# A change to a kernel

A Trainium2 kernel in Tile for eight cores. Each change is traced through the code before it is run; then its result is given, and at the end why.

## The inputs

From the reference program:

~~~python
D_MODEL = 1024
BATCH = 1
SEQ = 1024
DEPTH = 1
HEAD_DIM = D_MODEL // 16
ATTN_HEADS = 8
ATTN_KV_HEADS = 2
ATTN_GROUP = ATTN_HEADS // ATTN_KV_HEADS
ATTN_WIDTH = ATTN_HEADS * HEAD_DIM
KV_WIDTH = ATTN_KV_HEADS * HEAD_DIM
WINDOW = 128
BLOCK = 128
ROPE_THETA = 10000.0
POOL_WINDOWS = (2, 4, 8, 16)
POOL_GROUPS = 4
POOL_WIDTH = D_MODEL - ATTN_WIDTH
POOL_CH = POOL_WIDTH // POOL_GROUPS
MIX_WIDTH = ATTN_WIDTH + POOL_WIDTH
IN_WIDTH = ATTN_WIDTH + 2 * KV_WIDTH + POOL_WIDTH
PEER_HEADS = 8
PEER_N_KEYS = 128
PEER_N_EXPERTS = PEER_N_KEYS * PEER_N_KEYS
PEER_TOPK = 16
PEER_QDIM = 256
PEER_HALF = PEER_QDIM // 2
PEER_CHUNK = 128
DEEPNORM_ALPHA = (2.0 * DEPTH) ** 0.25
DEEPNORM_BETA = (8.0 * DEPTH) ** -0.25
LN_EPS = 1e-5
kernel_name = "hybrid_swa_sink_pool_peer_deepnorm_adaln"
_drawn_inputs = setup_float32
def setup_float32(seed: int = 0) -> dict:
    key = jax.random.key(0)
    ks = jax.random.split(key, 20)
    def nrm(k, shape, s):
        return jax.random.normal(k, shape, jnp.float32) * s
    col_scale = jnp.concatenate([
        jnp.ones((ATTN_WIDTH + KV_WIDTH,), jnp.float32),
        jnp.full((KV_WIDTH + POOL_WIDTH,), DEEPNORM_BETA, jnp.float32)])
    return {
        "x": nrm(ks[0], (BATCH, SEQ, D_MODEL), 1.0),
        "c": nrm(ks[1], (BATCH, D_MODEL), 1.0),
        "w_ada": nrm(ks[2], (DEPTH, D_MODEL, 6 * D_MODEL), 0.1 * D_MODEL ** -0.5),
        "b_ada": nrm(ks[3], (DEPTH, 6 * D_MODEL), 0.02),
        "w_in": nrm(ks[4], (DEPTH, D_MODEL, IN_WIDTH), D_MODEL ** -0.5) * col_scale,
        "attn_sinks": nrm(ks[5], (DEPTH, ATTN_HEADS), 1.0),
        "w_pool": nrm(ks[6], (DEPTH, POOL_GROUPS, POOL_CH, POOL_CH), POOL_CH ** -0.5),
        "pool_scale": 1.0 + nrm(ks[7], (DEPTH, POOL_WIDTH), 0.02),
        "w_out": nrm(ks[8], (DEPTH, MIX_WIDTH, D_MODEL), DEEPNORM_BETA * MIX_WIDTH ** -0.5),
        "ln1_g": 1.0 + nrm(ks[9], (DEPTH, D_MODEL), 0.02),
        "ln1_b": nrm(ks[10], (DEPTH, D_MODEL), 0.02),
        "w_pq": nrm(ks[11], (DEPTH, D_MODEL, PEER_HEADS * PEER_QDIM), D_MODEL ** -0.5),
        "peer_k1": nrm(ks[12], (DEPTH, PEER_N_KEYS, PEER_HALF), PEER_HALF ** -0.5),
        "peer_k2": nrm(ks[13], (DEPTH, PEER_N_KEYS, PEER_HALF), PEER_HALF ** -0.5),
        "peer_u": nrm(ks[14], (DEPTH, PEER_N_EXPERTS, D_MODEL), D_MODEL ** -0.5),
        "peer_v": nrm(ks[15], (DEPTH, PEER_N_EXPERTS, D_MODEL), DEEPNORM_BETA),
        "ln2_g": 1.0 + nrm(ks[16], (DEPTH, D_MODEL), 0.02),
        "ln2_b": nrm(ks[17], (DEPTH, D_MODEL), 0.02),
    }
def setup_float32(seed=0):
    import zlib
    import numpy as np
    out = dict(_drawn_inputs(seed))
    spreads = {}
    factors = {'attn_sinks': 8.0, 'pool_scale': 3.447, 'ln2_g': 2.86, 'ln2_b': 2.874}
    for name, (base, spread) in spreads.items():
        noise = np.random.default_rng([zlib.crc32(name.encode()), seed]).standard_normal(out[name].shape)
        drawn = base * np.exp(spread * noise) if base else spread * noise
        out[name] = __import__('jax').numpy.asarray(drawn.astype(out[name].dtype))
    for name, factor in factors.items():
        out[name] = (out[name] * factor).astype(out[name].dtype)
    return out
def setup_inputs():
    return {k: jnp.asarray(v).astype(jnp.bfloat16) for k, v in setup_float32(0).items()}
~~~

## The kernel

This version passes the check below. Lines that stand in the diff are not repeated here, as marked.

~~~python
import ml_dtypes
import numpy as np
import concourse.bass as bass
from concourse import mybir
BF = mybir.dt.bfloat16
HF = mybir.dt.float16
F32 = mybir.dt.float32
U16 = mybir.dt.uint16
ALU = mybir.AluOpType
ACTF = mybir.ActivationFunctionType
AX = mybir.AxisListType
GROUPS = [list(range(8))]
ALL = ("core_a", "core_b", "hbm")
ALPHA = 2.0 ** 0.25
EPS = 1e-5
NEG = -3.0e38
CAND = [(0, 1, 16), (1, 1, 8), (2, 2, 5), (4, 4, 3), (8, 8, 1)]
NCAND = sum(a * b for _, a, b in CAND)
def input_shard_spec():
    return {
        "w_ada": (None, None, ALL),
        "b_ada": (None, ALL),
        "peer_u": (None, ALL, None),
        "peer_v": (None, ALL, None),
    }
def _constants():
    ident = np.eye(128, dtype=np.float32)
    iota = np.broadcast_to(np.arange(128, dtype=np.float32), (128, 128))
    sel = np.zeros((2, 128, 32), np.float32)
    for i in range(2):
# ... lines 31 to 39 stand in the diff
        s = np.arange(256)[None, :]
        rel = q + 128 - s
        valid = (rel >= 0) & (rel < 128) & ((core > 0) | (s >= 128))
        cb[core, :, 0:256] = np.where(valid, 0.0, -1e30)
        for g, w in enumerate((2, 4, 8, 16)):
            for kb in range(2):
                src = np.arange(128)[:, None] + (kb - 1) * 128
                t = np.arange(128)[None, :]
                pos_t = t + core * 128
                cnt = np.minimum(pos_t + 1, w).astype(np.float32)
                inside = (src <= t) & (src > t - w) & (src + core * 128 >= 0)
                band = np.where(inside, 1.0 / cnt, 0.0) - (src == t)
                o = 256 + (g * 2 + kb) * 128
                cb[core, :, o : o + 128] = band
        cb[core, :, 1280:1408] = ident
# ... lines 55 to 60 stand in the diff
        cf[core, :, 0:256] = np.cos(ang)
        cf[core, :, 256:512] = np.sin(ang) * sign
        cf[core, :, 512:640] = ident
    return cb.astype(ml_dtypes.bfloat16), cf
def kernel(tc, ins, outs):
    nc = tc.nc
# ... lines 67 to 76 stand in the diff
        nc.allow_low_precision("bf16 operands with fp32 accumulation"),
        tc.sbuf_pool(name="big", bufs=1) as big,
        tc.sbuf_pool(name="keep", bufs=1) as keep,
        tc.psum_pool(name="ps", bufs=1) as ps,
    ):
        def at(off, shape, dt, name):
            return big.tile(shape, dt, name=name, offset=off)
        def pg():
            return ps.tile([128, 512], F32, name="pg", tag="pg", bufs=4)
        def ph():
            return ps.tile([128, 512], F32, name="ph", tag="ph", bufs=2)
# ... lines 88 to 94 stand in the diff
        o = VR
        cf = at(o, [128, 640], F32, "cf"); o += 2560
        xo = at(o, [128, 1024], BF, "xo"); o += 2048
        xp = at(o, [128, 1024], BF, "xp"); o += 2048
# ... lines 99 to 122 stand in the diff
        nc.sync.dma_start(out=vrows[16:20], in_=ins["pool_scale"][0].rearrange("(a b) -> a b", a=4))
        nc.sync.dma_start(out=sink_[:], in_=ins["attn_sinks"][0:1, :].to_broadcast((128, 8)))
        nc.sync.dma_start(out=w_pool[:], in_=ins["w_pool"][0].rearrange("g c e -> c g e"))
        nc.sync.dma_start(out=kk[:, 0], in_=ins["peer_k1"][0])
# ... lines 127 to 140 stand in the diff
        nc.gpsimd.tensor_copy(out=identh[:], in_=ident)
        one = keep.tile([1, 128], HF, name="one")
        nc.vector.memset(one[:], 1.0)
        mhalf = keep.tile([128, 1], F32, name="mhalf")
        nc.gpsimd.memset(mhalf[:], -0.5)
        nc.scalar.preload_act_table_set("natural_log_exp_and_others")
        pt = ptr()
        nc.tensor.transpose(pt[:, 0:8], c_rows[:], ident[0:8, 0:8])
        cT = keep.tile([128, 8], F32, name="cT")
        sc = keep.tile([128, 8], HF, name="sc")
        ec = keep.tile([128, 8], F32, name="ec")
        nc.vector.tensor_copy(out=cT[:], in_=pt[:, 0:8])
        nc.scalar.activation(ec[:], cT[:], ACTF.Exp, scale=-1.0)
        nc.vector.tensor_scalar(out=ec[:], in0=ec[:], scalar1=1.0, scalar2=None, op0=ALU.add)
        nc.vector.reciprocal(ec[:], ec[:])
        nc.vector.tensor_tensor(out=sc[:], in0=cT[:], in1=ec[:], op=ALU.mult)
        mod_mine = keep.tile([1, 768], HF, name="mod_mine")
        for n0, nn in ((0, 512), (512, 256)):
            pm = pg()
            for a in range(8):
                nc.tensor.matmul(pm[0:1, 0:nn], lhsT=sc[:, a : a + 1], rhs=w_ada[:, a, n0 : n0 + nn],
                                 start=(a == 0), stop=(a == 7))
            nc.vector.tensor_tensor(out=mod_mine[:, n0 : n0 + nn], in0=pm[0:1, 0:nn], in1=b_row[:, n0 : n0 + nn], op=ALU.add)
        with tc.collective(replica_groups=GROUPS, shared_outs=[mod_all[:]], sems=1, stream="mod") as cc:
            (recv,) = cc.sems
            inc = cc.remote_dma_broadcast_einops(mod_all[:], mod_mine[:], remote_sem=recv, repeat="R p f -> S p R f")
            cc.wait_inc(recv, inc, acquire=[mod_all[:]])
        mod_row = mod_all[:].rearrange("p r f -> p (r f)")
        xT_at = o
        xT = at(o, [128, 8, 256], HF, "xT"); o += 4096
        hT = at(o, [128, 8, 256], HF, "hT"); o += 4096
        for b, src in enumerate((xp, xo)):
            pt = ptr()
# ... lines 174 to 188 stand in the diff
        nc.vector.tensor_copy(out=vT[:], in_=pt[:, 0:20])
        kT = keep.tile([128, 2, 128], BF, name="kT")
        pt = ptr()
        for i in range(2):
            nc.tensor.transpose(pt[:, i * 128 : (i + 1) * 128], kk[:, i], ident)
        nc.vector.tensor_copy(out=kT[:], in_=pt[:, 0:256].rearrange("p (i k) -> p i k", i=2))
        nc.vector.tensor_copy(out=identf[:], in_=cf[:, 512:640])
        modT = keep.tile([128, 4, 8], F32, name="modT")
        pm = pg()
        for k, base in enumerate((0, 1024, 3072, 4096)):
            for a in range(8):
                nc.tensor.matmul(pm[:, k * 8 + a : k * 8 + a + 1], lhsT=mod_row[0:1, base + a * 128 : base + (a + 1) * 128],
                                 rhs=one[0:1, 0:1], start=True, stop=True)
        pmv = pm[:, 0:32].rearrange("p (k a) -> p k a", k=4)
        nc.vector.tensor_copy(out=modT[:, 0:4:2], in_=pmv[:, 0:4:2])
        nc.vector.tensor_scalar(out=modT[:, 1:4:2], in0=pmv[:, 1:4:2], scalar1=1.0, scalar2=None, op0=ALU.add)
        for a in range(8):
            if a % 2 == 0:
                nc.vector.tensor_scalar(out=hT[:, a], in0=xT[:, a], scalar1=modT[:, 1, a : a + 1], scalar2=modT[:, 0, a : a + 1],
                                        op0=ALU.mult, op1=ALU.add)
            else:
                nc.scalar.activation(hT[:, a], xT[:, a], ACTF.Identity, bias=modT[:, 0, a : a + 1], scale=modT[:, 1, a : a + 1])
        cosb, sinb = cf[:, 0:256], cf[:, 256:512]
        qT = at(o, [128, 4, 128], HF, "qT"); o += 1024
        kTt = at(o, [128, 2, 256], HF, "kTt"); o += 1024
        ra = at(o, [128, 512], HF, "ra"); o += 1024
# ... lines 215 to 234 stand in the diff
        nc.vector.tensor_tensor(out=v4(ra[:]), in0=v4(pq[:]), in1=bc(cosb[:, 128:256], 4), op=ALU.mult)
# ... lines 236 to 242 stand in the diff
                nc.tensor.matmul(pv[:, 0:128], lhsT=hT[:, a, b * 128 : (b + 1) * 128], rhs=w_in[:, a, 640:768], start=(a == 0), stop=(a == 7))
            for a in range(8):
# ... lines 245 to 251 stand in the diff
        assert o <= WR
        mx = keep.tile([128, 8], F32, name="mx")
        nm = keep.tile([128, 8], F32, name="nm")
# ... lines 255 to 288 stand in the diff
        nc.vector.tensor_copy(out=mixT[:, 0:4], in_=v4(po[:]))
        pd = keep.tile([128, 4, 128], HF, name="pd")
        pw = ph()
        for g in range(4):
            for b in range(2):
                nc.tensor.matmul(pw[:, g * 128 : (g + 1) * 128], lhsT=pp[:, b, g * 128 : (g + 1) * 128],
                                 rhs=cb[:, 256 + (g * 2 + b) * 128 : 256 + (g * 2 + b + 1) * 128], start=(b == 0), stop=(b == 1))
        nc.scalar.copy(out=pd[:], in_=v4(pw[:]))
        py = ph()
# ... lines 298 to 312 stand in the diff
            pmx = pg()
            for m in range(8):
                nc.tensor.matmul(pmx[:], lhsT=mixT[:, m], rhs=w_out[:, m, n * 512 : (n + 1) * 512], start=(m == 0), stop=(m == 7))
            sl = slice(n * 512, (n + 1) * 512)
            nc.vector.tensor_tensor(out=zt[:, sl], in0=pmx[:], in1=g1b[:, sl], op=ALU.mult)
            nc.vector.scalar_tensor_tensor(out=z[:, sl], in0=xo[:, sl], scalar=ALPHA, in1=zt[:, sl], op0=ALU.mult, op1=ALU.add)
            nc.vector.bn_stats(out=st[:, n], in_=z[:, sl])
        nc.vector.bn_aggr(out=mv[:], in_=st[:].rearrange("p a b -> p (a b)"))
        nc.vector.tensor_scalar(out=mv[:, 1:2], in0=mv[:, 1:2], scalar1=EPS, scalar2=None, op0=ALU.add)
        nc.gpsimd.tensor_tensor(out=mv[:, 1:2], in0=mv[:, 1:2], in1=mhalf[:], op=ALU.pow)
        zn = keep.tile([128, 1024], HF, name="zn")
        A2 = keep.tile([128, 8], F32, name="A2")
        B2 = keep.tile([128, 8], F32, name="B2")
        nc.vector.tensor_tensor(out=A2[:], in0=vT[:, 0:8], in1=modT[:, 3], op=ALU.mult)
        nc.vector.tensor_tensor(out=B2[:], in0=vT[:, 8:16], in1=modT[:, 3], op=ALU.mult)
        nc.vector.tensor_tensor(out=B2[:], in0=B2[:], in1=modT[:, 2], op=ALU.add)
        h2 = keep.tile([128, 8, 128], HF, name="h2")
        h2all = at(HR, [128, 8, 8, 128], HF, "h2all")
# ... lines 331 to 337 stand in the diff
                if a % 2 == 0:
                    nc.vector.tensor_scalar(out=h2[:, aa], in0=pt[:, a * 128 : (a + 1) * 128], scalar1=A2[:, aa : aa + 1],
                                            scalar2=B2[:, aa : aa + 1], op0=ALU.mult, op1=ALU.add)
                else:
                    nc.scalar.activation(h2[:, aa], pt[:, a * 128 : (a + 1) * 128], ACTF.Identity, bias=B2[:, aa : aa + 1], scale=A2[:, aa : aa + 1])
        with tc.collective(replica_groups=GROUPS, shared_outs=[h2all[:]], sems=1, stream="h2") as cc:
            (recv,) = cc.sems
# ... lines 345 to 363 stand in the diff
        cmb = at(o, [128, 8, NCAND], F32, "cmb"); o += 8 * NCAND * 4
        cm2 = at(o, [128, 8, NCAND], F32, "cm2"); o += 8 * NCAND * 4
        c16 = at(o, [128, 8, 16], F32, "c16"); o += 512
        ex = at(o, [128, 8, 16], F32, "ex"); o += 512
        rows = at(o, [128, 3, 8, 16], F32, "rows"); o += 1536
        sm = at(o, [128, 4, 8], F32, "sm"); o += 128
        wk = [at(o + 512 * i, [128, 128], F32, "wk%d" % i) for i in range(4)]; o += 2048
        k1T, k2T = kT[:, 0], kT[:, 1]
        for grp in range(4):
            pq4 = pg()
            for i in range(4):
                m = grp * 4 + i
                for a in range(8):
                    nc.tensor.matmul(pq4[:, i * 128 : (i + 1) * 128], lhsT=w_pq[:, a, m * 128 : (m + 1) * 128], rhs=h2[:, a],
                                     start=(a == 0), stop=(a == 7))
            pv4 = pq4[:].rearrange("p (h s t) -> p s h t", h=2, s=2)
            nc.scalar.copy(out=q1T[:, grp * 2 : grp * 2 + 2], in_=pv4[:, 0])
            nc.scalar.copy(out=q2T[:, :, grp * 2 : grp * 2 + 2].rearrange("p t h -> p h t"), in_=pv4[:, 1])
        for hg in range(4):
            psc = pg()
            for i in range(2):
                h = hg * 2 + i
                nc.tensor.matmul(psc[:, (2 * i) * 128 : (2 * i + 1) * 128], lhsT=q1T[:, h], rhs=k1T, start=True, stop=True)
                nc.tensor.matmul(psc[:, (2 * i + 1) * 128 : (2 * i + 2) * 128], lhsT=q2T[:, :, h], rhs=k2T, start=True, stop=True)
            for i in range(2):
                h = hg * 2 + i
                for half, vx in ((0, v1), (1, v2)):
                    sc_ = psc[:, (2 * i + half) * 128 : (2 * i + half + 1) * 128]
                    w = wk[2 * (h % 2) + half]
                    nc.vector.max(out=vx[:, h, 0:8], in_=sc_)
                    nc.vector.match_replace(out=w[:], in_to_replace=vx[:, h, 0:8], in_values=sc_, imm_value=NEG)
                    nc.vector.max(out=vx[:, h, 8:16], in_=w[:])
                    if half == 0:
                        nc.vector.max_index(out=i1[:, h, 0:8], in_max=vx[:, h, 0:8], in_values=sc_)
                        nc.vector.max_index(out=i1[:, h, 8:16], in_max=vx[:, h, 8:16], in_values=w[:])
        off = 0
        for i0, ni, nj in CAND:
            nc.vector.tensor_tensor(out=cmb[:, :, off : off + ni * nj].rearrange("p h (i j) -> p h i j", j=nj),
                                    in0=v1[:, :, i0 : i0 + ni].unsqueeze(3).to_broadcast((128, 8, ni, nj)),
                                    in1=v2[:, :, 0:nj].unsqueeze(2).to_broadcast((128, 8, ni, nj)), op=ALU.add)
            off += ni * nj
        for h in range(8):
            nc.vector.max(out=c16[:, h, 0:8], in_=cmb[:, h])
            nc.vector.match_replace(out=cm2[:, h], in_to_replace=c16[:, h, 0:8], in_values=cmb[:, h], imm_value=NEG)
            nc.vector.max(out=c16[:, h, 8:16], in_=cm2[:, h])
        b16 = lambda t: t.unsqueeze(2).to_broadcast((128, 8, 16))
        nc.vector.tensor_tensor(out=ex[:], in0=c16[:], in1=b16(c16[:, :, 0]), op=ALU.subtract)
        nc.scalar.activation(ex[:], ex[:], ACTF.Exp)
        nc.vector.tensor_reduce(out=sm[:, 0], in_=ex[:], axis=AX.X, op=ALU.add)
        nc.scalar.activation(sm[:, 0], sm[:, 0], ACTF.Ln)
        nc.vector.tensor_tensor(out=sm[:, 0], in0=sm[:, 0], in1=c16[:, :, 0], op=ALU.add)
        ab = at(o, [128, 2, 8, 2], F32, "ab"); o += 128
        for i, vx in enumerate((v1, v2)):
            nc.vector.scalar_tensor_tensor(out=ab[:, i], in0=vx[:, :, 0:16:15], scalar=-1.0, in1=vx[:, :, 0:16:15], op0=ALU.mult, op1=ALU.max)
        nc.vector.tensor_tensor(out=ab[:, 0], in0=ab[:, 0], in1=ab[:, 1], op=ALU.add)
        nc.vector.tensor_tensor(out=sm[:, 1], in0=ab[:, 0, :, 0], in1=ab[:, 0, :, 1], op=ALU.add)
        nc.vector.scalar_tensor_tensor(out=sm[:, 1], in0=sm[:, 1], scalar=-(2.0 ** -21), in1=c16[:, :, 15], op0=ALU.mult, op1=ALU.add)
        nc.vector.tensor_copy(out=rows[:, 0], in_=i1[:])
        nc.vector.tensor_tensor(out=rows[:, 1], in0=v1[:], in1=b16(sm[:, 0]), op=ALU.subtract)
        nc.vector.tensor_tensor(out=rows[:, 2], in0=b16(sm[:, 1]), in1=v1[:], op=ALU.subtract)
        i1T = keep.tile([128, 128], HF, name="i1T")
        biasT = keep.tile([128, 128], F32, name="biasT")
        thrT = keep.tile([128, 128], F32, name="thrT")
        prt = ptr(F32)
        for i in range(3):
            nc.tensor.transpose(prt[:, i * 128 : (i + 1) * 128], rows[:, i].rearrange("p h i -> p (h i)"), identf[:])
# ... lines 430 to 477 stand in the diff
        for j in range(4):
            part = at(UT + 8 * KB + (j % 2) * 4 * KB, [128, 2, 1024], HF, "part%d" % j)
            got = at(UT + 16 * KB + (j % 3) * 4 * KB, [128, 2, 1024], HF, "got%d" % j)
            for i in range(2):
                t0 = (2 * j + i) * 16
# ... lines 483 to 489 stand in the diff
                        nc.tensor.matmul(pox[:], lhsT=act[:, k].rearrange("p r t -> p (r t)"), rhs=vw[:, k, n * 512 : (n + 1) * 512],
                                         start=(k == 0), stop=(k == 15))
                nc.vector.tensor_copy(out=part[:, i, 0:512], in_=po0[:])
                nc.scalar.copy(out=part[:, i, 512:1024], in_=po1[:])
            with tc.collective(replica_groups=GROUPS, shared_outs=[got[:]], sems=1, stream="y%d" % (j % 2)) as cc:
                (recv,) = cc.sems
# ... lines 496 to 503 stand in the diff
                sl = slice(n * 512, (n + 1) * 512)
                pred = ph()
                for i in range(2):
                    nc.tensor.matmul(pred[pr, :], lhsT=cb[:, 1536 + 32 * i : 1568 + 32 * i], rhs=got[:, i, sl], start=(i == 0), stop=(i == 1),
                                     tile_position=(0, 32 * j))
                nc.vector.tensor_tensor(out=zf[pr, sl], in0=pred[pr, :], in1=g2b[pr, sl], op=ALU.mult)
                nc.vector.scalar_tensor_tensor(out=zf[pr, sl], in0=x1[pr, sl], scalar=ALPHA, in1=zf[pr, sl], op0=ALU.mult, op1=ALU.add)
                nc.vector.bn_stats(out=st2[pr, n], in_=zf[pr, sl])
            nc.vector.bn_aggr(out=mv2[pr], in_=st2[pr].rearrange("p a b -> p (a b)"))
            nc.vector.tensor_scalar(out=mv2[pr, 1:2], in0=mv2[pr, 1:2], scalar1=EPS, scalar2=None, op0=ALU.add)
            nc.gpsimd.tensor_tensor(out=mv2[pr, 1:2], in0=mv2[pr, 1:2], in1=mhalf[pr], op=ALU.pow)
# ... lines 515 to 521 stand in the diff
                cc.wait_inc(recv, inc, acquire=[allx[pr]])
            nc.sync.dma_start(out=out[0].rearrange("(r p) d -> p r d", r=8)[pr], in_=allx[pr])
~~~

## The check

Each version is built for the chip and then run in the instruction-level simulator with its race detector on. The run must end, and the outputs must be finite and agree with the reference within bounds. A version can fail by a data race, a semaphore race, a deadlock, NaN or inf, wrong values, a read of memory that it has not written, or a refusal by the build. The simulator fills memory that was never written with NaN and refuses most reads of bytes that still belong to an earlier tile. Tile gives a tile its slot at its first write; tiles of one tag take their slots in the order in which the code first writes them, while other ready work may be reordered; a deadlock over slots is found when the kernel is built.

## Change 1, to the kernel above

~~~diff
--- before.py
+++ after.py
@@ -31,9 +31,16 @@
         for r in range(8):
             for t in range(16):
                 sel[i, r * 16 + t, i * 16 + t] = 1.0
-    cb = np.zeros((8, 128, 256 + 1024 + 128 + 128 + 64), np.float32)
+    cb = np.zeros((8, 128, 256 + 1024 + 128 + 128 + 64 + 640), np.float32)
     cf = np.zeros((8, 128, 256 + 256 + 128), np.float32)
     q = np.arange(128)[:, None]
+    rot = np.zeros((5, 128, 128), np.float32)
+    for p in range(128):
+        for v in range(2):
+            e = p % 64
+            rot[v, v * 64 + e, p] = 1.0
+            rot[2 + v, v * 64 + (e + 32) % 64, p] = 1.0
+        rot[4, (p // 64) * 64 + (p % 64 + 32) % 64, p] = 1.0
     half = 32
     freqs = (np.float32(10000.0) ** (-np.arange(half, dtype=np.float32) / np.float32(half))).astype(np.float32)
     for core in range(8):
@@ -55,6 +62,7 @@
         cb[core, :, 1408:1536] = iota
         cb[core, :, 1536:1568] = sel[0]
         cb[core, :, 1568:1600] = sel[1]
+        cb[core, :, 1600:2240] = rot.transpose(1, 0, 2).reshape(128, 640)
         pos = np.maximum(np.arange(256) + (core - 1) * 128, 0).astype(np.float32)
         ang = pos[None, :] * np.tile(freqs, 4)[:, None]
         sign = np.where((np.arange(128) % 64) < 32, -1.0, 1.0)[:, None]
@@ -67,10 +75,9 @@
     out = outs[0]
     cb_np, cf_np = _constants()
     cb_d = nc.inline_tensor(cb_np, name="const_bf")
+    ident_d = nc.inline_tensor(np.eye(128, dtype=np.float32).astype(ml_dtypes.bfloat16), name="const_id")
     cf_d = nc.inline_tensor(cf_np, name="const_f32")
     x, c = ins["x"], ins["c"]
-    pid = nc.sync.partition_id()
-    prev = (pid + 7) % 8
     KB = 1024
     with (
         nc.allow_non_contiguous_dma(reason="small vectors and strided weights"),
@@ -88,7 +95,9 @@
         def ptr(dt=BF):
             return ps.tile([128, 512 if dt == F32 else 1024], dt, name="ptr", tag="ptr", bufs=2)
         UT, VR, WR, XR, YR, HR = 0, 32 * KB, 64 * KB, 96 * KB, 128 * KB, 160 * KB
-        cb = keep.tile([128, 1600], BF, name="cb")
+        cb = keep.tile([128, 2240], BF, name="cb")
+        ident_t = keep.tile([128, 128], BF, name="ident_t")
+        ident_ = ident_t[:]
         c_rows = keep.tile([8, 128], BF, name="c_rows")
         vrows = keep.tile([20, 128], BF, name="vrows")
         sink_ = keep.tile([128, 8], BF, name="sink")
@@ -99,24 +108,24 @@
         w_ada = at(XR, [128, 8, 768], BF, "w_ada")
         w_in = at(XR + 12 * KB, [128, 8, 1280], BF, "w_in")
         w_out = at(XR + 32 * KB, [128, 8, 1024], BF, "w_out")
-        w_sw = at(XR + 48 * KB, [128, 8, 512], BF, "w_sw")
-        w_kd = at(XR + 56 * KB, [128, 8, 2, 2, 2, 64], BF, "w_kd")
         mod_all = at(HR, [1, 8, 768], HF, "mod_all")
         w_pool = at(HR + 12 * KB, [128, 4, 128], BF, "w_pool")
         b_row = at(HR + 13 * KB, [1, 768], BF, "b_row")
         kk = at(HR + 15 * KB, [128, 2, 128], BF, "kk")
-        w_pq = at(WR, [128, 8, 2048], BF, "w_pq")
-        nc.sync.dma_start(out=c_rows[:], in_=c[0].rearrange("(a b) -> a b", a=8))
-        nc.sync.dma_start(out=cb[:], in_=cb_d[bass.ds(pid, 1)].rearrange("o p n -> (o p) n"))
+        nc.scalar.dma_start(out=c_rows[:], in_=c[0].rearrange("(a b) -> a b", a=8))
         wa = ins["w_ada"][0].rearrange("(a p) n -> p a n", p=128)
         nc.sync.dma_start(out=w_ada[:, 0:4], in_=wa[:, 0:4])
         nc.sync.dma_start(out=w_ada[:, 4:8], in_=wa[:, 4:8])
-        nc.sync.dma_start(out=b_row[:], in_=ins["b_ada"][:, :])
+        nc.scalar.dma_start(out=b_row[:], in_=ins["b_ada"][:, :])
+        nc.scalar.dma_start(out=ident_, in_=ident_d[:, :])
+        pid = nc.sync.partition_id()
+        prev = (pid + 7) % 8
         nc.sync.dma_start(out=xo[:], in_=x[0, bass.ds(pid * 128, 128), :])
         nc.sync.dma_start(out=xp[:], in_=x[0, bass.ds(prev * 128, 128), :])
         wi = ins["w_in"][0].rearrange("(a p) n -> p a n", p=128)
         nc.sync.dma_start(out=w_in[:, 0:4], in_=wi[:, 0:4])
         nc.sync.dma_start(out=w_in[:, 4:8], in_=wi[:, 4:8])
+        nc.sync.dma_start(out=cb[:], in_=cb_d[bass.ds(pid, 1)].rearrange("o p n -> (o p) n"))
         nc.sync.dma_start(out=cf[:], in_=cf_d[bass.ds(pid, 1)].rearrange("o p n -> (o p) n"))
         nc.sync.dma_start(out=vrows[0:8], in_=ins["ln1_g"][0].rearrange("(a b) -> a b", a=8))
         nc.sync.dma_start(out=vrows[8:16], in_=ins["ln1_b"][0].rearrange("(a b) -> a b", a=8))
@@ -127,14 +136,18 @@
         nc.sync.dma_start(out=kk[:, 1], in_=ins["peer_k2"][0])
         wo = ins["w_out"][0]
         nc.sync.dma_start(out=w_out[:], in_=wo.rearrange("(a p) n -> p a n", p=128))
-        wq = ins["w_pq"][0].rearrange("(a p) n -> p a n", p=128)
+        un = at(WR, [128, 16, 1024], BF, "un")
+        usrc = ins["peer_u"][0].rearrange("(k p) n -> p k n", p=128)
         for i in range(4):
-            nc.sync.dma_start(out=w_pq[:, 2 * i : 2 * i + 2], in_=wq[:, 2 * i : 2 * i + 2])
+            nc.sync.dma_start(out=un[:, 4 * i : 4 * i + 4], in_=usrc[:, 4 * i : 4 * i + 4])
         sink_s = keep.tile([128, 8], F32, name="sink_s")
         sink = sink_s[:]
         nc.vector.tensor_copy(out=sink.rearrange("p (g k) -> p g k", g=2), in_=sink_[:].rearrange("p (k g) -> p g k", g=2))
+        nsink_s = keep.tile([128, 8], F32, name="nsink_s")
+        nsink = nsink_s[:]
+        nc.vector.tensor_scalar(out=nsink, in0=sink, scalar1=-1.0, scalar2=None, op0=ALU.mult)
         mask = cb[:, 0:256]
-        ident = cb[:, 1280:1408]
+        ident = ident_
         iota = cb[:, 1408:1536]
         identf = keep.tile([128, 128], F32, name="identf")
         identh = keep.tile([128, 128], HF, name="identh")
@@ -174,15 +187,6 @@
             for a in range(8):
                 nc.tensor.transpose(pt[:, a * 128 : (a + 1) * 128], src[:, a * 128 : (a + 1) * 128], ident)
             nc.vector.tensor_copy(out=xT[:, :, b * 128 : (b + 1) * 128], in_=pt[:].rearrange("p (a t) -> p a t", a=8))
-        wqk = w_in[:, :, 0:640].rearrange("p a (h s e) -> p a h s e", s=2, e=32)
-        wsv = w_sw[:].rearrange("p a (h s e) -> p a h s e", s=2, e=32)
-        wk_ = w_in[:, :, 512:640].rearrange("p a (v e) -> p a v e", v=2)
-        for u in range(2):
-            nc.vector.tensor_copy(out=w_kd[:, :, 0, :, u], in_=wk_)
-            for s in range(2):
-                nc.gpsimd.tensor_copy(out=w_kd[:, :, 1, :, u, 32 * s : 32 * s + 32], in_=wk_[:, :, :, 32 - 32 * s : 64 - 32 * s])
-        for s in range(2):
-            nc.vector.tensor_copy(out=wsv[:, :, :, s], in_=wqk[:, :, 0:8, 1 - s])
         vT = keep.tile([128, 20], F32, name="vT")
         pt = ptr()
         nc.tensor.transpose(pt[:, 0:20], vrows[:], ident[0:20, 0:20])
@@ -215,20 +219,28 @@
         rb = at(o, [128, 512], HF, "rb"); o += 1024
         rc = at(o, [128, 512], HF, "rc"); o += 1024
         rd = at(o, [128, 512], HF, "rd"); o += 1024
-        pk, pks, pq, pqs = pg(), pg(), pg(), pg()
-        for w, pkx in ((0, pk), (1, pks)):
-            for v in range(2):
-                for a in range(8):
-                    nc.tensor.matmul(pkx[:, v * 256 : (v + 1) * 256], lhsT=w_kd[:, a, w, v].rearrange("p u e -> p (u e)"), rhs=hT[:, a],
-                                     start=(a == 0), stop=(a == 7))
-        for w, pqx in ((w_in, pq), (w_sw, pqs)):
-            for j in range(4):
-                for a in range(8):
-                    nc.tensor.matmul(pqx[:, j * 128 : (j + 1) * 128], lhsT=w[:, a, j * 128 : (j + 1) * 128], rhs=hT[:, a, 128:256],
-                                     start=(a == 0), stop=(a == 7))
         v4 = lambda t: t.rearrange("p (j t) -> p j t", j=4)
         v2_ = lambda t: t.rearrange("p (j t) -> p j t", j=2)
         bc = lambda t, n: t.unsqueeze(1).to_broadcast((128, n, t.shape[-1]))
+        rot = cb[:, 1600:2240].rearrange("p (i n) -> p i n", i=5)
+        kn = at(o, [128, 256], HF, "kn"); o += 512
+        qn = at(o, [128, 512], HF, "qn"); o += 1024
+        pkn = ph()
+        for a in range(8):
+            nc.tensor.matmul(pkn[:, 0:256], lhsT=w_in[:, a, 512:640], rhs=hT[:, a], start=(a == 0), stop=(a == 7))
+        nc.scalar.copy(out=kn[:], in_=pkn[:, 0:256])
+        pq = pg()
+        for j in range(4):
+            for a in range(8):
+                nc.tensor.matmul(pq[:, j * 128 : (j + 1) * 128], lhsT=w_in[:, a, j * 128 : (j + 1) * 128], rhs=hT[:, a, 128:256],
+                                 start=(a == 0), stop=(a == 7))
+        nc.scalar.copy(out=qn[:], in_=pq[:])
+        pk, pks, pqs = pg(), pg(), pg()
+        for v in range(2):
+            nc.tensor.matmul(pk[:, v * 256 : (v + 1) * 256], lhsT=rot[:, v], rhs=kn[:], start=True, stop=True)
+        for v in range(2):
+            nc.tensor.matmul(pks[:, v * 256 : (v + 1) * 256], lhsT=rot[:, 2 + v], rhs=kn[:], start=True, stop=True)
+        nc.tensor.matmul(pqs[:], lhsT=rot[:, 4], rhs=qn[:], start=True, stop=True)
         nc.vector.tensor_tensor(out=v2_(rc[:]), in0=v2_(pk[:]), in1=bc(cosb, 2), op=ALU.mult)
         nc.vector.tensor_tensor(out=v2_(rd[:]), in0=v2_(pks[:]), in1=bc(sinb, 2), op=ALU.mult)
         nc.vector.tensor_tensor(out=kTt[:], in0=v2_(rc[:]), in1=v2_(rd[:]), op=ALU.add)
@@ -236,7 +248,7 @@
         nc.vector.tensor_tensor(out=v4(rb[:]), in0=v4(pqs[:]), in1=bc(sinb[:, 128:256], 4), op=ALU.mult)
         nc.vector.tensor_tensor(out=qT[:], in0=v4(ra[:]), in1=v4(rb[:]), op=ALU.add)
         vv = at(o, [128, 2, 128], HF, "vv"); o += 512
-        pp = at(xT_at, [128, 2, 512], HF, "pp")
+        pp = at(o, [128, 2, 512], HF, "pp"); o += 2048
         for b in range(2):
             pv, pl = ph(), ph()
             for a in range(8):
@@ -245,7 +257,18 @@
                 nc.tensor.matmul(pl[:], lhsT=hT[:, a, b * 128 : (b + 1) * 128], rhs=w_in[:, a, 768:1280], start=(a == 0), stop=(a == 7))
             nc.scalar.copy(out=vv[:, b], in_=pv[:, 0:128])
             nc.scalar.copy(out=pp[:, b], in_=pl[:])
-        P = at(o, [128, 8, 256], HF, "P"); o += 4096
+        g1b = at(YR + 16 * KB, [128, 1024], F32, "g1b")
+        g2b = keep.tile([128, 1024], HF, name="g2b")
+        for dst, base in ((g1b, 2048), (g2b, 5120)):
+            for n in range(2):
+                pgt = ptr(F32)
+                nc.tensor.matmul(pgt[:], lhsT=one[0:1, :], rhs=mod_row[0:1, base + n * 512 : base + (n + 1) * 512], start=True, stop=True)
+                nc.scalar.activation(dst[:, n * 512 : (n + 1) * 512], pgt[:], ACTF.Identity, bias=1.0)
+        w_pq = at(XR, [128, 8, 2048], BF, "w_pq")
+        wq = ins["w_pq"][0].rearrange("(a p) n -> p a n", p=128)
+        for i in range(4):
+            nc.sync.dma_start(out=w_pq[:, 2 * i : 2 * i + 2], in_=wq[:, 2 * i : 2 * i + 2])
+        P = at(xT_at, [128, 8, 256], HF, "P")
         PT = at(o, [128, 4, 512], HF, "PT"); o += 4096
         diag = at(o, [128, 8, 128], HF, "diag"); o += 2048
         mixT = keep.tile([128, 8, 128], HF, name="mixT")
@@ -255,34 +278,37 @@
         rs = keep.tile([128, 8], F32, name="rs")
         es = keep.tile([128, 8], F32, name="es")
         S = []
+        po = ph()
         for b in range(4):
             sp = pg()
+            g, kv = b // 2, b % 2
+            hs = slice(2 * b, 2 * b + 2)
             for i in range(2):
-                g, kv = b // 2, b % 2
                 nc.tensor.matmul(sp[:, i * 256 : (i + 1) * 256], lhsT=ident, rhs=mask, start=True, stop=False, skip_group_check=True)
                 nc.tensor.matmul(sp[:, i * 256 : (i + 1) * 256], lhsT=qT[g * 64 : (g + 1) * 64, 2 * kv + i], rhs=kTt[g * 64 : (g + 1) * 64, kv],
                                  start=False, stop=True, skip_group_check=True)
-            nc.vector.tensor_reduce(out=mx[:, 2 * b : 2 * b + 2], in_=sp[:].rearrange("p (i k) -> p i k", i=2), axis=AX.X, op=ALU.max)
+            nc.vector.tensor_reduce(out=mx[:, hs], in_=sp[:].rearrange("p (i k) -> p i k", i=2), axis=AX.X, op=ALU.max)
+            nc.vector.scalar_tensor_tensor(out=nm[:, hs], in0=mx[:, hs], scalar=-0.125, in1=nsink[:, hs], op0=ALU.mult, op1=ALU.min)
             S.append(sp)
-        nc.vector.scalar_tensor_tensor(out=mx[:], in0=mx[:], scalar=0.125, in1=sink, op0=ALU.mult, op1=ALU.max)
-        nc.vector.tensor_scalar(out=nm[:], in0=mx[:], scalar1=-1.0, scalar2=None, op0=ALU.mult)
-        nc.vector.tensor_tensor(out=es[:], in0=sink, in1=mx[:], op=ALU.subtract)
-        nc.scalar.activation(es[:], es[:], ACTF.Exp)
-        for h in range(8):
-            nc.scalar.activation(P[:, h], S[h // 2][:, (h % 2) * 256 : (h % 2 + 1) * 256], ACTF.Exp,
-                                 bias=nm[:, h : h + 1], scale=0.125, accum_out=rs[:, h : h + 1])
-        nc.vector.tensor_tensor(out=rs[:], in0=rs[:], in1=es[:], op=ALU.add)
-        nc.vector.reciprocal(rs[:], rs[:])
-        nc.vector.tensor_tensor(out=diag[:], in0=bc(ident, 8), in1=rs[:].unsqueeze(2).to_broadcast((128, 8, 128)), op=ALU.mult)
-        po = ph()
+            for i in range(2):
+                h = 2 * b + i
+                nc.scalar.activation(P[:, h], sp[:, i * 256 : (i + 1) * 256], ACTF.Exp,
+                                     bias=nm[:, h : h + 1], scale=0.125, accum_out=rs[:, h : h + 1])
         for b in range(4):
             g, kv = b // 2, b % 2
+            hs = slice(2 * b, 2 * b + 2)
+            nc.gpsimd.tensor_tensor(out=es[:, hs], in0=sink[:, hs], in1=nm[:, hs], op=ALU.add)
+            nc.scalar.activation(es[:, hs], es[:, hs], ACTF.Exp)
+            nc.vector.tensor_tensor(out=rs[:, hs], in0=rs[:, hs], in1=es[:, hs], op=ALU.add)
+            nc.vector.reciprocal(rs[:, hs], rs[:, hs])
+            (nc.gpsimd if b == 0 else nc.vector).tensor_tensor(
+                out=diag[:, hs], in0=bc(ident, 2), in1=rs[:, hs].unsqueeze(2).to_broadcast((128, 2, 128)), op=ALU.mult)
             pt4 = pg()
             for i in range(2):
                 for kb in range(2):
                     nc.tensor.matmul(pt4[:, (kb * 2 + i) * 128 : (kb * 2 + i + 1) * 128], lhsT=P[:, 2 * b + i, kb * 128 : (kb + 1) * 128],
                                      rhs=diag[:, 2 * b + i], start=True, stop=True)
-            (nc.scalar.copy if b % 2 else nc.vector.tensor_copy)(out=PT[:, b], in_=pt4[:])
+            (nc.vector.tensor_copy if b % 2 else nc.scalar.copy)(out=PT[:, b], in_=pt4[:])
             for kb in range(2):
                 nc.tensor.matmul(po[g * 64 : (g + 1) * 64, kv * 256 : (kv + 1) * 256], lhsT=vv[:, kb, kv * 64 : (kv + 1) * 64],
                                  rhs=PT[:, b, kb * 256 : (kb + 1) * 256], start=(kb == 0), stop=(kb == 1))
@@ -298,15 +324,8 @@
         for g in range(4):
             nc.tensor.matmul(py[:, g * 128 : (g + 1) * 128], lhsT=w_pool[:, g], rhs=pd[:, g], start=True, stop=True)
         nc.vector.tensor_tensor(out=mixT[:, 4:8], in0=v4(py[:]), in1=vT[:, 16:20].unsqueeze(2).to_broadcast((128, 4, 128)), op=ALU.mult)
-        g1b = at(XR, [128, 1024], F32, "g1b")
-        g2b = keep.tile([128, 1024], F32, name="g2b")
-        for dst, base in ((g1b, 2048), (g2b, 5120)):
-            for n in range(2):
-                pgt = ph()
-                nc.tensor.matmul(pgt[:], lhsT=one[0:1, :], rhs=mod_row[0:1, base + n * 512 : base + (n + 1) * 512], start=True, stop=True)
-                nc.vector.tensor_scalar(out=dst[:, n * 512 : (n + 1) * 512], in0=pgt[:], scalar1=1.0, scalar2=None, op0=ALU.add)
-        z = at(XR + 4 * KB, [128, 1024], F32, "z")
-        zt = at(XR + 8 * KB, [128, 1024], F32, "zt")
+        z = at(YR + 20 * KB, [128, 1024], F32, "z")
+        zt = at(YR + 24 * KB, [128, 1024], F32, "zt")
         st = keep.tile([128, 2, 6], F32, name="st")
         mv = keep.tile([128, 2], F32, name="mv")
         for n in range(2):
@@ -331,7 +350,7 @@
         for n in range(2):
             sl = slice(n * 512, (n + 1) * 512)
             nc.vector.tensor_scalar(out=zn[:, sl], in0=z[:, sl], scalar1=mv[:, 0:1], scalar2=mv[:, 1:2], op0=ALU.subtract, op1=ALU.mult)
-            pt = ptr(HF)
+            pt = ps.tile([128, 1024], HF, name="ph", tag="ph", bufs=2)
             for a in range(4):
                 aa = n * 4 + a
                 nc.tensor.transpose(pt[:, a * 128 : (a + 1) * 128], zn[:, aa * 128 : (aa + 1) * 128], identh[:])
@@ -345,19 +364,15 @@
             inc = cc.remote_dma_broadcast_einops(h2all[:].rearrange("p r a t -> p r (a t)"), h2[:].rearrange("p a t -> p (a t)"),
                                                  remote_sem=recv, repeat="R p f -> S p R f")
             cc.wait_inc(recv, inc, acquire=[h2all[:]])
-        uT = at(UT, [128, 16, 8, 128], BF, "uT")
+        uT = [at(UT + 16 * KB * i, [128, 8, 8, 128], BF, "uT%d" % i) for i in range(2)]
         for k in range(16):
-            ur = keep.tile([128, 1024], BF, name="ur", tag="ur", bufs=2)
-            nc.sync.dma_start(out=ur[:], in_=ins["peer_u"][0, k * 128 : (k + 1) * 128, :])
             pt = ptr()
             for a in range(8):
-                nc.tensor.transpose(pt[:, a * 128 : (a + 1) * 128], ur[:, a * 128 : (a + 1) * 128], ident)
-            (nc.vector.tensor_copy if k % 2 else nc.scalar.copy)(out=uT[:, k], in_=pt[:].rearrange("p (a e) -> p a e", a=8))
-        vw = at(VR, [128, 16, 1024], BF, "vw")
-        vsrc = ins["peer_v"][0].rearrange("(k p) n -> p k n", p=128)
+                nc.tensor.transpose(pt[:, a * 128 : (a + 1) * 128], un[:, k, a * 128 : (a + 1) * 128], ident)
+            (nc.vector.tensor_copy if k % 2 else nc.scalar.copy)(out=uT[k // 8][:, k % 8], in_=pt[:].rearrange("p (a e) -> p a e", a=8))
         o = YR
         q1T = at(o, [128, 8, 128], HF, "q1T"); o += 2048
-        q2T = at(o, [128, 128, 8], HF, "q2T"); o += 2048
+        q2T = keep.tile([128, 128, 8], HF, name="q2T")
         v1 = at(o, [128, 8, 16], F32, "v1"); o += 512
         v2 = at(o, [128, 8, 16], F32, "v2"); o += 512
         i1 = at(o, [128, 8, 16], U16, "i1"); o += 256
@@ -430,48 +445,73 @@
         nc.vector.tensor_copy(out=i1T[:], in_=prt[:, 0:128])
         nc.vector.tensor_copy(out=biasT[:], in_=prt[:, 128:256])
         nc.vector.tensor_copy(out=thrT[:], in_=prt[:, 256:384])
-        gs = at(WR, [128, 8, 16, 128], HF, "gs")
-        for q in range(32):
+        fence = at(VR, [128, 8], HF, "fence")
+        nc.gpsimd.tensor_copy(out=fence[:], in_=h2all[:, 7, 7, 0:8])
+        vw = at(VR, [128, 16, 1024], BF, "vw")
+        vsrc = ins["peer_v"][0].rearrange("(k p) n -> p k n", p=128)
+        for i in range(4):
+            nc.sync.dma_start(out=vw[:, 4 * i : 4 * i + 4], in_=vsrc[:, 4 * i : 4 * i + 4])
+        hid = at(XR, [128, 16, 1024], HF, "hid")
+        gs = [at(WR + 8 * KB * j, [128, 8, 16, 32], HF, "gs%d" % j) for j in range(4)]
+        gr = [at(YR + 8 * KB * j, [128, 8, 16, 32], HF, "gr%d" % j) for j in range(4)]
+        todo = [(k, n, a) for k in range(16) for n in range(2) for a in range(8)]
+        cur = {}
+        def stage1(m, evac):
+            for k, n, a in todo[:m]:
+                if a == 0:
+                    cur["p"] = ph()
+                nc.tensor.matmul(cur["p"][:], lhsT=uT[k // 8][:, k % 8, a], rhs=h2all[:, n * 4 : n * 4 + 4, a], start=(a == 0), stop=(a == 7))
+                if a == 7:
+                    e = evac[(2 * k + n) % len(evac)]
+                    (nc.scalar.copy if e == "A" else nc.vector.tensor_copy)(out=hid[:, k, n * 512 : (n + 1) * 512], in_=cur["p"][:])
+            del todo[:m]
+        psas, Es, As, Bs = {}, {}, {}, {}
+        def replicate(q):
             t0 = q * 4
-            psa = pg()
+            psa = psas[q] = pg()
             qr = keep.tile([128, 4, 8, 16], HF, name="qr", tag="qr", bufs=2)
             nc.gpsimd.tensor_copy(out=qr[:], in_=q2T[:, t0 : t0 + 4].unsqueeze(3).to_broadcast((128, 4, 8, 16)))
             for i in range(4):
                 nc.tensor.matmul(psa[:, i * 128 : (i + 1) * 128],
                                  lhsT=qr[:, i].rearrange("p h j -> p (h j)"), rhs=k2T, start=True, stop=True)
             E = keep.tile([128, 4, 128], HF, name="E", tag="E", bufs=2)
-            B = keep.tile([128, 4, 128], HF, name="B", tag="B", bufs=2)
-            A = keep.tile([128, 4, 128], HF, name="A", tag="A", bufs=2)
+            B = Bs[q] = keep.tile([128, 4, 128], HF, name="B", tag="B", bufs=3)
+            A = As[q] = keep.tile([128, 4, 128], HF, name="A", tag="A", bufs=3)
             tcol = lambda t: t[:, t0 : t0 + 4].unsqueeze(2).to_broadcast((128, 4, 128))
-            nc.vector.tensor_tensor(out=A[:], in0=bc(iota, 4), in1=tcol(i1T), op=ALU.is_equal)
             for i in range(4):
                 nc.scalar.activation(E[:, i], psa[:, i * 128 : (i + 1) * 128], ACTF.Exp, bias=biasT[:, t0 + i : t0 + i + 1])
             nc.vector.tensor_tensor(out=B[:], in0=v4(psa[:]), in1=tcol(thrT), op=ALU.is_ge)
             (nc.gpsimd if q % 2 else nc.vector).tensor_tensor(out=B[:], in0=B[:], in1=E[:], op=ALU.mult)
+            nc.vector.tensor_tensor(out=A[:], in0=bc(iota, 4), in1=tcol(i1T), op=ALU.is_equal)
+        def gate(q):
+            t0 = (q % 8) * 4
             psg = pg()
             for i in range(4):
-                nc.tensor.matmul(psg[:, i * 128 : (i + 1) * 128], lhsT=B[:, i], rhs=A[:, i], start=True, stop=True)
-            nc.scalar.copy(
-                out=gs[:, :, :, t0 : t0 + 4].rearrange("p c k t -> p t (c k)"), in_=v4(psg[:]))
-        gr = at(YR, [128, 8, 16, 128], HF, "gr")
-        with tc.collective(replica_groups=GROUPS, shared_outs=[gr[:]], sems=1, stream="gate") as cc:
-            (recv,) = cc.sems
-            inc = cc.remote_dma_broadcast_einops(gr[:].rearrange("p r k t -> p r (k t)"), gs[:].rearrange("p s k t -> p s (k t)"),
-                                                 remote_sem=recv, rearrange="R p S f -> S p R f")
-            cc.wait_inc(recv, inc, acquire=[gr[:]])
-        hid = at(XR, [128, 16, 1024], HF, "hid")
-        for k in range(16):
-            for n in range(2):
-                phd = ph()
-                for a in range(8):
-                    nc.tensor.matmul(phd[:], lhsT=uT[:, k, a], rhs=h2all[:, n * 4 : n * 4 + 4, a], start=(a == 0), stop=(a == 7))
-                (nc.scalar.copy if (k * 2 + n) % 3 == 0 else nc.vector.tensor_copy)(out=hid[:, k, n * 512 : (n + 1) * 512], in_=phd[:])
-        for i in range(4):
-            nc.sync.dma_start(out=vw[:, 4 * i : 4 * i + 4], in_=vsrc[:, 4 * i : 4 * i + 4])
-        lg = at(WR + 24 * KB, [128, 4, 1024], BF, "lg")
+                nc.tensor.matmul(psg[:, i * 128 : (i + 1) * 128], lhsT=Bs[q][:, i], rhs=As[q][:, i], start=True, stop=True)
+            nc.scalar.copy(out=gs[q // 8][:, :, :, t0 : t0 + 4].rearrange("p c k t -> p t (c k)"), in_=v4(psg[:]))
+        def exchange(j):
+            with tc.collective(replica_groups=GROUPS, shared_outs=[gr[j][:]], sems=1, stream="gate%d" % (j % 2)) as cc:
+                (recv,) = cc.sems
+                inc = cc.remote_dma_broadcast_einops(gr[j][:].rearrange("p r k t -> p r (k t)"), gs[j][:].rearrange("p s k t -> p s (k t)"),
+                                                     remote_sem=recv, rearrange="R p S f -> S p R f")
+                cc.wait_inc(recv, inc, acquire=[gr[j][:]])
+        with tc.manual_schedule(engines={mybir.EngineType.PE}):
+            stage1(80, "A")
+            replicate(0)
+            replicate(1)
+            for q in range(32):
+                stage1(2, "AD")
+                if q + 2 < 32:
+                    replicate(q + 2)
+                stage1(3 + q % 2 if q < 31 else 8, "AD")
+                gate(q)
+                if q % 8 == 7:
+                    exchange(q // 8)
+            stage1(len(todo), "AD")
+        lg = at(HR, [128, 4, 1024], BF, "lg")
         for i, nm_ in enumerate(("ln1_g", "ln1_b", "ln2_g", "ln2_b")):
             nc.sync.dma_start(out=lg[:, i], in_=ins[nm_][0:1, :].to_broadcast((128, 1024)))
-        x1 = at(UT + 28 * KB, [128, 1024], F32, "x1")
+        x1 = at(HR + 8 * KB, [128, 1024], F32, "x1")
         nc.gpsimd.tensor_tensor(out=x1[:], in0=zn[:], in1=lg[:, 0], op=ALU.mult)
         nc.gpsimd.tensor_tensor(out=x1[:], in0=x1[:], in1=lg[:, 1], op=ALU.add)
         hv = hid[:].rearrange("p k (r t) -> p k r t", r=8)
@@ -483,7 +523,7 @@
                 act = at(UT + i * 4 * KB, [128, 16, 8, 16], HF, "act%d%d" % (j, i))
                 nc.scalar.activation(act[:], hv[:, :, :, t0 : t0 + 16], ACTF.Gelu)
                 nc.vector.tensor_tensor(out=act[:].rearrange("p k r t -> p r k t"), in0=act[:].rearrange("p k r t -> p r k t"),
-                                        in1=gr[:, :, :, t0 : t0 + 16], op=ALU.mult)
+                                        in1=gr[j][:, :, :, i * 16 : i * 16 + 16], op=ALU.mult)
                 po0, po1 = pg(), pg()
                 for k in range(16):
                     for n, pox in enumerate((po0, po1)):
@@ -496,8 +536,8 @@
                 inc = cc.remote_dma_broadcast_einops(got[:], part[:], remote_sem=recv, rearrange="R (S t) i n -> S (R t) i n", sizes={"t": 16})
                 cc.wait_inc(recv, inc, acquire=[got[:]])
             pr = slice(32 * j, 32 * j + 32)
-            zf = at(WR, [128, 1024], F32, "zf%d" % j) if j == 0 else zf
-            xf = at(WR + 4 * KB, [128, 1024], BF, "xf%d" % j) if j == 0 else xf
+            zf = at(UT + 28 * KB, [128, 1024], F32, "zf%d" % j) if j == 0 else zf
+            xf = at(HR + 12 * KB, [128, 1024], BF, "xf%d" % j) if j == 0 else xf
             st2 = keep.tile([128, 2, 6], F32, name="st2", tag="st2", bufs=2)
             mv2 = keep.tile([128, 2], F32, name="mv2", tag="mv2", bufs=2)
             for n in range(2):
@@ -515,7 +555,7 @@
             nc.vector.tensor_scalar(out=zf[pr], in0=zf[pr], scalar1=mv2[pr, 0:1], scalar2=mv2[pr, 1:2], op0=ALU.subtract, op1=ALU.mult)
             nc.vector.tensor_tensor(out=zf[pr], in0=zf[pr], in1=lg[pr, 2], op=ALU.mult)
             nc.vector.tensor_tensor(out=xf[pr], in0=zf[pr], in1=lg[pr, 3], op=ALU.add)
-            allx = at(WR + 8 * KB, [128, 8, 1024], BF, "allx") if j == 0 else allx
+            allx = at(WR, [128, 8, 1024], BF, "allx") if j == 0 else allx
             with tc.collective(replica_groups=GROUPS, shared_outs=[allx[pr]], sems=1, stream="o%d" % (j % 2)) as cc:
                 (recv,) = cc.sems
                 inc = cc.remote_dma_broadcast_einops(allx[pr], xf[pr], remote_sem=recv, repeat="R p f -> S p R f")
~~~

### Trace

1. Hunks in order.
- `cb` grows from 1600 to 2240 columns; five 128x128 `rot` matrices go in 1600:2240.
- `ident` gets its own DRAM constant and tile `ident_t`; `c_rows`, `b_row` and `ident_` load on the scalar queue; `pid` is read later.
- `w_sw` and `w_kd` go, with the copies that filled them. WR first holds `un` (peer_u rows); `w_pq` moves to XR. `nsink` is new.
- The rotated q and k come from `rot` matmuls on `kn` and `qn`. `pp` gets its own bytes; `P` goes to `xT_at`.
- `g1b`, `z` and `zt` move to YR+16K..28K; `g2b` becomes fp16; `pgt` uses tag `ptr`.
- Softmax is split per pair of heads, partly on gpsimd.
- The zn transposes use tag `ph`; `uT` is two tiles; `q2T` moves to `keep`.
- `fence` and `vw` load early. Gate and first expert matmul are interleaved with PE order fixed; `gs`/`gr` become four tiles and four exchanges.
- `lg`, `x1` and `xf` move to HR, `zf` to UT+28K, `allx` to WR.

2. Constants. 256+1024+128+128+64+640 = 2240, matching the tile. `rot.transpose(1, 0, 2).reshape(128, 640)` puts matrix i at 1600+128i, as the "p (i n)" view reads. A matmul computes lhsT.T @ rhs, so `rot[:, v]` gives out[p] = kn[v*64 + p%64]: head v duplicated on both halves, as `w_kd[..., 0, :, u]` did. `rot[2+v]` takes (e+32)%64, as the removed 32-wide half swaps did. `rot[4]` swaps within each 64-row block, as `w_sw` did. Values are unchanged except for one fp16 rounding of `kn` and `qn`.

3. Early loads. Does anything read `ident` before its DMA? It is `ident_t[:]`, written by `nc.scalar.dma_start(out=ident_, ...)` ahead of `identh` and the first transpose in code, so a tracked dependency exists. `pid` is still on sync and precedes `xo`, `xp`, `cb` and `cf`, its users.

4. VR bytes. cf 2560, xo 2048, xp 2048 make 6656; xT and hT bring 14848; qT, kTt and ra..rd bring 20992; kn and qn 22528; vv 23040; pp 25088; PT 29184; diag 31232. The limit is 32768, so the assert holds. `P` is 8*256*2 = 4096 bytes, exactly xT. The readers of xT are the eight hT writes, all earlier in code, so xT's release orders them before P.

5. XR, YR, WR. `un` is 32 KiB, filling WR. `w_pq` is 32 KiB over `w_ada` (12K) and `w_in` (20K). The last w_in reader is the `pl` matmul loop, printed before `w_pq = at(XR, ...)`. Could g1b overwrite w_out? w_out ends at YR+16K, where g1b begins; z and zt run to YR+28K. The PEER scratch from YR sums to about 11 KiB and w_out's reads come earlier. No overlap lacks a preceding last reader.

6. Keep space. Growth: cb 1280, ident_t 256, nsink 32, q2T 2048, third A and B slots 2048. Shrinkage: two `ur` slots 4096, g2b 2048. Net is minus 480 bytes, and the big pool's end stays at HR+16K.

7. Softmax. nm = min(-0.125*mx, -sink) = -max(0.125*mx, sink), the old nm. es = sink + nm equals the old sink - mx. The gpsimd operands `sink`, `nm`, `es`, `ident`, `rs` and `diag` are all SBUF; the Trainium skill's PSUM page bars GpSimd only from PSUM. The slices 2b..2b+1 of mx, nm, rs, es and diag are each written before use.

8. PSUM. Tag pg: pq, pk, pks, pqs fill four slots, freed by the qn copy and the rope products; then four `sp`, each freed by two exps; then `pt4`. Can `po = ph()`, created early, hold a slot? Its slot comes at first write, in the second loop, after pv and pl are evacuated. pw and py then cycle through two slots. The zn tile is 1024 fp16 = 2048 bytes, one bank. Nothing is stuck.

9. Is the fence legal? `fence` copies h2all[:, 7, 7, 0:8] as [128, 8], SBUF to SBUF. Its first write waits for the old VR tiles (cf, xo, diag, P), whose readers are all earlier. vw then waits for fence. Gpsimd blocks until h2 arrives, but this core's h2 send precedes it, so no cross-core cycle appears.

10. Stage1 counts. todo has 16*2*8 = 256. The opening 80 are ten whole groups, alternating two ph slots, copied by scalar. Then q even takes 5, q odd takes 6: q=0..30 uses 16*5+15*6 = 170, leaving 6. At q=31 two and then the last four run, and the final call takes zero. Groups split across calls keep `cur["p"]`, a bank of their own; interleaved psa and psg matmuls target pg banks, so their start flags clear other banks.

11. Slots in the interleave. Write order in pg is psa0, psa1, psa2, psg0, psa3, psg1. psa needs only exp and is_ge to free; psg needs its scalar copy. A and B hold q, q+1, q+2: three slots. At q=1, replicate(3) needs the slot of A0, whose reader gate(0) is already earlier on PE. At q=15, replicate(17) reuses slot 14%3 after gate(14). At q=31 no replicate runs. E and qr have two slots and are consumed inside replicate. No backward wait exists in PE order.

12. Gate shapes. gs is 8*16*32*2 = 8192 bytes; four fill WR, over `un`, whose readers are the uT transposes. Tokens (q%8)*4 in tile q//8 match `gr[j][:, :, :, i*16 : i*16+16]` for t0 = 32j+16i. "(c k)" merges since the c stride 512 is 16*32. Could a peer write gr over live scratch? q2T, still read by replicate, has moved to keep; i1T, biasT and thrT are keep copies. gr is declared in shared_outs, so its readiness covers the earlier YR tiles. Streams gate0/gate1 alternate with one recv and a wait_inc each, like y%d.

13. HR and UT tail. h2all's last readers are the final stage1 matmuls; lg 8K, x1 4K and xf 2K end at HR+14K. act 8K, part 8K, got 12K and zf 4K fill UT's 32K exactly, after uT. allx covers gs0 and gs1, whose sends belong to earlier collectives.

14. Engine rules. The gate activation `bias=1.0` gives 1+gate, as before; the ScalarE page allows an immediate bias. g2b in fp16 is an SBUF operand beside fp32 PSUM. The bf16 rot with fp16 kn repeats the kind of mix in w_in with hT, and neither is fp32.

15. Weighing. No step ended in a fault. The riskiest new access is the remote write of gr[0] into YR while replicate still runs; `q2T = keep.tile(...)` together with `shared_outs=[gr[j][:]]` closes it. The remaining risk is how the builder treats collectives inside the fixed PE order, which the lines do not show. The forecast is a pass.

Verdict before the run: it passes the check (chance of passing: 82 in 100).

### Result

The version passed the check.

## Why change 1 passed

A near version deadlocked:

~~~text
concourse.bass_interp.DeadlockException: Deadlock detected!
Tile zt_511 (needed by I-523, InstTensorTensor from kernel.py::336) is waiting for a slot of tag 'offset=106496 bytes=4096 bufs=1 align_bytes=32' of pool 'big' (bufs=1); live tiles on the bytes of that tag's free slots: w_pq_390.
Tile got0_2130 (needed by I-2210, InstRemoteDMABroadcastHostgenTriggerAnt from kernel.py::534) is waiting for a slot of tag 'offset=16384 bytes=4096 bufs=1 align_bytes=32' of pool 'big' (bufs=1); live tiles on the bytes of that tag's free slots: uT1_575.
[cut]
~~~

From that version to this one:

~~~diff
--- before.py
+++ after.py
@@ -325,6 +325,6 @@
             nc.tensor.matmul(py[:, g * 128 : (g + 1) * 128], lhsT=w_pool[:, g], rhs=pd[:, g], start=True, stop=True)
         nc.vector.tensor_tensor(out=mixT[:, 4:8], in0=v4(py[:]), in1=vT[:, 16:20].unsqueeze(2).to_broadcast((128, 4, 128)), op=ALU.mult)
-        z = at(XR + 4 * KB, [128, 1024], F32, "z")
-        zt = at(XR + 8 * KB, [128, 1024], F32, "zt")
+        z = at(YR + 20 * KB, [128, 1024], F32, "z")
+        zt = at(YR + 24 * KB, [128, 1024], F32, "zt")
         st = keep.tile([128, 2, 6], F32, name="st")
         mv = keep.tile([128, 2], F32, name="mv")
~~~

The easiest place to break was the byte range for `z` and `zt`. The change loads `w_pq` at `XR` before `z` and `zt` are first written, and its [128, 8, 2048] bf16 shape holds `XR` to `XR + 32 KB`. Its last readers are the `pq4` matmuls, which take `rhs=h2[:, a]`. `h2` comes from `zn`, `zn` from `z`, and `z` from `zt`.

In the near version `zt = at(XR + 8 * KB, ...)` lies inside `w_pq`: 96 KiB + 8 KiB is 106496, the offset in the message. `zt_511` waits for `w_pq_390` to be released, while that release waits for matmuls that need `zt`. The second line, `got0_2130` behind `uT1_575`, is likely downstream: `uT1` is read by matmuls over `h2all`, which also needs `h2`.

Here `zt = at(YR + 24 * KB, ...)` and `z` at `YR + 20 * KB` avoid `w_pq` altogether. `w_out` ends at `YR + 16 KB`, `g1b` fills the next 4 KiB, and `z` and `zt` run to `YR + 28 KB`.

The deciding rule, from the message and the stated slot behaviour, is that a tile cannot take bytes of a live tile, even if that tile's remaining readers depend on it. The kernel before the change was safe because `w_pq` sat at `WR`, away from `z` and `zt` in `XR`.

On a chip. No chip run of this version is shown, and a pass in the simulator leaves that open.

The trace in hindsight. The forecast was right. Step 5 decided it by placing `w_pq` in XR and `g1b`, `z` and `zt` in YR up to 28 KiB. It tested them only against `w_out`, though, and never followed `w_pq`'s own last readers through `h2` back to `zt`, which is the cycle that the near version hit.

Step 9 is false: "Its first write waits for the old VR tiles (cf, xo, diag, P)". `fence` is 8 fp16 values, 16 bytes at `VR`, so of these it overlaps only `cf`; `vw`, 32 KiB, meets the others.

The pass settles, for the simulator, step 15's doubts about collectives within the fixed PE order and about `gr[0]` landing in YR. Step 12's statement on `shared_outs` rested on builder behaviour that is not printed.

To carry over. When a weight load is moved onto reused bytes, find its last reader and trace that reader's inputs backwards; no tile that those inputs need may first be written on the same bytes in between.
